# A change to a kernel

A Trainium2 kernel in Tile. Each change is traced through the code before it is run; then its result is given, and at the end why.

## The inputs

From the reference program:

~~~python
D_MODEL = 1024
BATCH = 1
SEQ = 256
DEPTH = 2
ATTN_HEADS = 8
ATTN_KV_HEADS = 2
ATTN_HEAD_DIM = D_MODEL // ATTN_HEADS
ATTN_WIDTH = ATTN_HEADS * ATTN_HEAD_DIM
ATTN_KV_WIDTH = ATTN_KV_HEADS * ATTN_HEAD_DIM
ATTN_ROT_DIM = ATTN_HEAD_DIM // 4
IDX_HEADS = 8
IDX_DIM = 64
IDX_ROT_DIM = IDX_DIM // 4
INDEX_TOPK = 256
Q_BLOCK = 128
ROPE_THETA = 500000.0
GDN_HEADS = 8
GDN_DK = 128
GDN_DV = 128
GDN_QK_WIDTH = GDN_HEADS * GDN_DK
GDN_WIDTH = GDN_HEADS * GDN_DV
GDN_QKV_WIDTH = 2 * GDN_QK_WIDTH + GDN_WIDTH
CONV_K = 4
CHUNK = 64
N_BRANCH = 2
NORM_EPS = 1e-6
IN_SPLITS = [
    ATTN_WIDTH,
    ATTN_KV_WIDTH,
    ATTN_KV_WIDTH,
    ATTN_WIDTH,
    IDX_HEADS * IDX_DIM,
    IDX_DIM,
    IDX_HEADS,
    GDN_QKV_WIDTH,
    GDN_WIDTH,
    GDN_HEADS,
    GDN_HEADS,
    N_BRANCH * D_MODEL,
]
IN_COLS = sum(IN_SPLITS)
IN_SPLIT_IDX = [sum(IN_SPLITS[:i + 1]) for i in range(len(IN_SPLITS) - 1)]
MEM_LEN = 256
MAX_GROUPS = 8
N_BRANCHES = 4
MLA_HEADS = 4
def setup_inputs(seed=0):
    out = dict(first_inputs(seed))
    for name, value in second_inputs(seed + 1).items():
        if name != "x":
            out[name + "_2"] = value
    return out
def setup_inputs(seed=0):
    import zlib
    import numpy as np
    out = dict(_drawn_inputs(seed))
    spreads = {}
    factors = {'norm_gain': 2.796,
     'gdn_norm_gain': 5.653,
     'idx_k_gain': 6.153,
     'final_gain': 2.843,
     'mem_2': 6.915,
     'mla_q_norm_2': 8.0,
     'mla_w_qb_2': 4.566,
     'mla_kv_norm_2': 8.0,
     'mla_w_kvb_2': 3.063,
     'fox_forget_bias_2': 4.296,
     'w_mem_kv_2': 6.401}
    for name, (base, spread) in spreads.items():
        noise = np.random.default_rng([zlib.crc32(name.encode()), seed]).standard_normal(out[name].shape)
        drawn = base * np.exp(spread * noise) if base else spread * noise
        out[name] = __import__('jax').numpy.asarray(drawn.astype(out[name].dtype))
    for name, factor in factors.items():
        out[name] = (out[name] * factor).astype(out[name].dtype)
    return out
~~~

## The kernel

This version passes the check below. Parts that the changes do not touch are left out, as marked.

~~~python
import math
from contextlib import ExitStack
import numpy as np
import concourse.bass as bass
import concourse.tile as tile
from concourse import mybir
from concourse.masks import make_identity
F32 = mybir.dt.float32
F32R = mybir.dt.float32r
I32 = mybir.dt.int32
AF = mybir.ActivationFunctionType
OP = mybir.AluOpType
AX = mybir.AxisListType
PSUM = bass.MemoryType.PSUM
P = 128
D = 1024
NEG = -1.0e30
FILL = -3.0e38
TAKEN = -3.3e38
EPS = 1e-6
LN_EPS = 1e-5
ALPHA = 4.0 ** 0.25
AHEAD = 100
EARLY = 3
ORDER_DSA = """qi*2 q0*2 q1*2 kv*2 s0*4 s1*4 a00*4 a01*4 a10*4 a11*4"""
ORDER_LP = "c*17 lp*5"
ORDER_INV = "inv*6 v*9"
ORDER_GDN = "gdn*9 z*9"
ORDER = """mla mq mq mla sqk sqk mem0 sqk mem1 sqk mla mem0 mem0 mla0 fqk mem1 mem1 mla1 stick fqk mla0 mla0 fqk
 mla1 mla1 fqk fqk bias fv stick fox0 gz fox1 stick gz fox0 fox0 fox1 fox1"""
def _freqs():
    return [(base ** (-np.arange(0, rot, 2) / rot)).astype(np.float32)
            for base, rot in ((500000.0, 32), (500000.0, 16), (10000.0, 32))]
def _plan():
    ar = np.arange
    pad = lambda n: np.full(n, -1)
    plan = {}
    def group(name, l, key, cols, kt=8, sub=None):
        n = len(cols)
        per = max(1, 1024 // n) if sub is None else sub
        pieces = [(k, min(per, kt - k), cols) for k in range(0, kt, per)]
        chunks, cur, size = [], [], 0
        for p in pieces:
            w = p[1] * n
            if size + w > 2048:
                chunks.append(cur)
                cur, size = [], 0
            cur.append(p)
            size += w
        chunks.append(cur)
        plan[key] = [(name, l, c) for c in chunks]
    def cols_b(name, l, key, cols, kt=8):
        tiles = [(0, kt, cols[i:i + P]) for i in range(0, len(cols), P)]
        plan[key] = [(name, l, tiles[i:i + 2]) for i in range(0, len(tiles), 2)]
# ... lines 55 to 71 left out
    c_q, c_kv, k_r, sq, sk, sv, fq, fk, fv, ff, mq, gz, mr = [ar(o[i], o[i + 1]) for i in range(13)]
    h4 = ar(4)[:, None] * 128
    for l in range(2):
        group("w_in_2", l, ("cq", l), np.concatenate([c_q, k_r, ff]))
        group("w_in_2", l, ("ckv", l), np.concatenate([c_kv, sv]))
        group("mla_w_qb_2", l, ("qb", l), ar(384), kt=3)
        group("mla_w_kvb_2", l, ("kvb", l),
              np.concatenate([(h4 + ar(64)).ravel(), (h4 + 64 + ar(64)).ravel()]), kt=2)
        cols_b("w_in_2", l, ("mq", l), mq)
        cols_b("w_in_2", l, ("sqk", l), np.concatenate([sq, sk]))
        cols_b("w_in_2", l, ("fqk", l), np.concatenate([fq, fk, mr]))
        group("w_in_2", l, ("fv", l), fv)
        for j in range(2):
            group("w_in_2", l, ("gz", j, l), gz[512 * j:512 * j + 512])
        group("w_out_2", l, ("wo2", l), ar(1024))
        for n in range(4):
            plan["mu", n, l] = [("w_merge_up_2", l, [(0, 1, ar(1024 * n, 1024 * n + 1024))])]
            plan["wb", n, l] = [(("w_branch_2", n), l, [(0, 2, ar(512)), (0, 2, ar(512, 1024))])]
        cols_b("w_mem_kv_2", l, ("mk", l), ar(256))
        group("w_mem_kv_2", l, ("mv", l), ar(256, 512))
    return plan
def _place(plan):
    at, where = 0, {}
    for key, chunks in plan.items():
        where[key] = []
        for _, _, pieces in chunks:
            f = sum(nk * len(c) for _, nk, c in pieces)
            where[key].append((at, f))
            at += P * f
    return where, at
_PLAN = _plan()
_WHERE, _TOTAL = _place(_PLAN)
def drive(steps, order, keep=()):
    for w in order.split():
        n, _, r = w.partition("*")
        for _ in range(int(r or 1)):
            next(steps[n], None)
    for n, g in steps.items():
        assert n in keep or next(g, None) is None, n
class Kernel:
    def __init__(self, tc, ctx, a, out, stop=4, dump=None):
# ... lines 113 to 115 left out
        pool = lambda name, bufs, **kw: ctx.enter_context(tc.tile_pool(name=name, bufs=bufs, **kw))
# ... lines 117 to 123 left out
        self.dram = pool("dram", 1, space=bass.MemoryType.DRAM)
        self.pm = pool("pm", 4, space=PSUM)
        self.ps = pool("ps", 4, space=PSUM)
    def dbg(self, name, ap):
        if name in self.dump:
            self.nc.sync.dma_start(self.dump[name], ap)
    def fetch(self, key, pools=None):
        nc = self.nc
        got = []
        rawp, hip = pools or (self.raw, self.hl)
        w = self.a["wall"]
        with self.tc.high_priority(offset=self.ahead):
            for (name, l, pieces), (at, f) in zip(_PLAN[key], _WHERE[key]):
                p0 = 0
                for k, nk, cols in pieces:
                    n = nk * len(cols)
                    raw = rawp.tile([P, 1024], F32, name="raw")[:, :n]
                    nc.sync.dma_start(raw, bass.AP(tensor=w.tensor, offset=w.offset + at + P * p0, ap=[[n, P], [1, n]]))
                    hi = hip.tile([P, 1024], F32R, name="hi")[:, :n]
                    lo = hip.tile([P, 1024], F32R, name="lo")[:, :n]
                    nc.scalar.activation(hi, raw, AF.Copy)
                    nc.vector.tensor_tensor(lo, raw, hi.bitcast(F32), op=OP.subtract)
                    v = lambda t: t.rearrange("p (k c) -> p k c", k=nk)
                    got.append((k, nk, len(cols), v(hi), v(lo)))
                    p0 += n
        return got
    def mm3(self, ps, ah, al, wh, wl, first, last):
        m = self.nc.tensor.matmul
        m(ps, ah, wh, start=first, stop=False)
        m(ps, ah, wl, start=False, stop=False)
        m(ps, al, wh, start=False, stop=last)
    def proj_a(self, key, aT, kt=8):
        got = self.fetch(key)
        n = got[0][2]
        ps = [self.pm.tile([P, 512], F32, name="pm")[:, :n] for _ in range(2)]
        for g in got:
            for t in range(2):
                self.piece(ps[t], aT, t, g, kt)
        return ps
    def piece(self, ps, aT, t, g, kt):
        k, nk, _, wh, wl = g
        s = slice(t * P, t * P + P)
        for i in range(nk):
            self.mm3(ps, aT[0][:, k + i, s], aT[1][:, k + i, s], wh[:, i], wl[:, i], k + i == 0, k + i == kt - 1)
    def proj_t(self, keys, aT, kt=8, pools=None):
        got = [self.fetch(k, pools) for k in keys]
        out = [[], []]
        for t in range(2):
            for g in got:
                ps = self.pm.tile([P, 512], F32, name="pm")[:, :g[0][2]]
                for x in g:
                    self.piece(ps, aT, t, x, kt)
                out[t].append(ps)
        return [list(p) for p in zip(*out)]
    def proj_o(self, key, aT):
        got = self.fetch(key)
        ps = [[self.pm.tile([P, 512], F32, name="pm") for _ in range(2)] for _ in range(2)]
        c = [slice(0, 512), slice(512, 1024)]
        def go(gs, t, j):
            for k, _, _, wh, wl in gs:
                s = slice(t * P, t * P + P)
                self.mm3(ps[t][j], aT[0][:, k, s], aT[1][:, k, s], wh[:, 0, c[j]], wl[:, 0, c[j]], k == 0, k == 7)
# ... lines 186 to 193 left out
    def proj_b(self, key, aT):
        ah, al = aT
        for k, nk, _, wh, wl in self.fetch(key):
            ps = self.pm.tile([P, 512], F32, name="pm")[:, :256]
            for i in range(nk):
                self.mm3(ps, wh[:, i], wl[:, i], ah[:, i], al[:, i], i == 0, i == nk - 1)
            yield ps
    def rsqrt(self, dst, src, n):
        v = self.nc.vector
        y = self.tiny.tile([P, 32], F32, name="rs_y")[:, :n]
        if n == 1:
            h = self.tiny.tile([P, 1], F32, name="rs_h")
            q = self.tiny.tile([P, 1], F32, name="rs_q")
# ... lines 207 to 212 left out
        w = self.tiny.tile([P, 32], F32, name="rs_w")[:, :n]
# ... lines 214 to 218 left out
    def small(self, n, name):
        return self.tiny.tile([P, n], F32, name=name)
# ... lines 221 to 238 left out
    def transposes(self, srcs, out_p=P):
        ps = self.ps.tile([P, 4, P], F32, name="ps")
        for i, s in enumerate(srcs):
            self.nc.tensor.transpose(ps[:out_p, i], s, self.ident)
        return ps
    def split(self, ps, hi, lo):
        self.nc.scalar.activation(hi, ps, AF.Copy)
        self.nc.vector.tensor_tensor(lo, ps, hi.bitcast(F32), op=OP.subtract)
    def to_act(self, src, t, aT, kt=8):
        for k in range(0, kt, 4):
            n = min(4, kt - k)
            ps = self.transposes([src[:, (k + i) * P:(k + i + 1) * P] for i in range(n)])
            s = (slice(None), slice(k, k + n), slice(t * P, t * P + P))
            self.split(ps[:, :n], aT[0][s], aT[1][s])
    def act_tiles(self, pool, kt=8, tag="h"):
        return (pool.tile([P, kt, 256], F32R, name=tag + "_hi"), pool.tile([P, kt, 256], F32R, name=tag + "_lo"))
    def wide(self, src, n):
        return bass.AP(tensor=src.tensor, offset=src.offset, ap=[[0, P], [1, n]])
    def start(self):
        nc = self.nc
        self.x = self.xp.tile([P, 2, D], F32, name="x")
        for t in range(2):
            nc.sync.dma_start(self.x[:, t], self.a["x"][t])
        self.ident = self.c.tile([P, P], F32, name="ident")
        make_identity(nc, self.ident)
    def setup(self):
# ... lines 265 to 267 left out
        def load(name, shape, src, pool=c1):
            t = pool.tile(shape, F32, name=name)
            nc.gpsimd.dma_start(t, src)
            return t
        wide = self.wide
        ones = self.ones = c.tile([P, P], F32, name="ones")
        v.memset(ones, 1.0)
        self.up = c.tile([P, P], F32, name="up")
        g.affine_select(out=self.up, in_=ones, pattern=[[1, P]], compare_op=OP.is_ge, fill=0.0, base=0,
                        channel_multiplier=-1)
        self.ntri = c.tile([P, P], F32, name="ntri")
        v.tensor_scalar(self.ntri, ones, -1.0, None, op0=OP.mult)
        self.nones = c.tile([P, P], F32, name="nones")
# ... lines 281 to 283 left out
        self.m8 = c.tile([P, 256], F32, name="m8")
        v.tensor_scalar(self.m8[:, :P], self.up, -8.0, None, op0=OP.mult)
        v.memset(self.m8[:, P:], -8.0)
        self.cm = c.tile([P, 256], F32, name="cm")
# ... lines 288 to 290 left out
        self.Y0 = c1.tile([P, 16, 32], F32, name="Y0")
# ... lines 292 to 297 left out
        pos = c1.tile([P, 2, 2], I32, name="pos")
        nc.gpsimd.dma_start(pos, a["pos"])
        fr = load("freq", [P, 40], wide(a["freq"], 40))
        posf = c1.tile([P, 2, 2], F32, name="posf")
        v.tensor_copy(posf, pos)
        ang = c1.tile([P, 2, 2, 40], F32, name="ang")
# ... lines 304 to 306 left out
        TWO_PI = 2 * math.pi
        n = c1.tile([P, 2, 40], F32, name="ang_n")
# ... lines 309 to 327 left out
        sc = c1.tile([P, 2, 2, 40], F32, name="sincos")
        nc.scalar.activation(sc, ang, AF.Sin)
        self.ropes = []
        for lo, n in ((0, 16), (16, 8), (24, 16)):
            cr = c if lo == 24 else c1
            cc = cr.tile([P, 2, 2 * n], F32, name=f"cos{lo}")
            ss = cr.tile([P, 2, 2 * n], F32, name=f"sin{lo}")
# ... lines 335 to 351 left out
    def gains(self, pool, src, n, tag="gain"):
        t = pool.tile([P, n], F32, name=tag)
        self.nc.sync.dma_start(t, self.wide(src, n))
        return t
    def rope(self, x, table, heads, pool):
        cc, ss, n = table
        v = self.nc.vector
        tmp = pool.tile([P, 2, heads, 2 * n], F32, name="rope_t")
        b = lambda t: t.unsqueeze(2).to_broadcast([P, 2, heads, t.shape[-1]])
        v.tensor_tensor(tmp[..., :n], x[..., n:], b(ss[:, :, :n]), op=OP.mult)
        v.tensor_tensor(tmp[..., n:], x[..., :n], b(ss[:, :, n:]), op=OP.mult)
        v.tensor_tensor(x, x, b(cc), op=OP.mult)
        v.tensor_tensor(x, x, tmp, op=OP.add)
    def rms_rows(self, x, n, t_sum):
        m = t_sum.shape[-1]
        r = self.small(32, "rms_r")[:, :m]
        self.nc.vector.tensor_scalar(r, t_sum, 1.0 / n, EPS, op0=OP.mult, op1=OP.add)
        self.rsqrt(r, r, m)
        return r
    def norm_x(self, pool, gain, inplace=False):
        nc = self.nc
        gain = self.gains(pool, gain, D)
        for t in range(2):
            s2 = self.small(2, "nx_s2")
            ss = self.small(1, "nx_ss")
            h = pool.tile([P, D], F32, name=f"hrow{t}")
# ... lines 378 to 386 left out
    def scoped(self, name, bufs=1, side="left"):
        return self.tc.tile_pool(name=name, bufs=bufs, side=side, reuse_waits="tile")
    def layer1(self, l):
        v, hT = self.nc.vector, self.aT
# ... lines 391 to 395 left out
        with self.scoped("lay") as lay, self.scoped("mix", 2) as mx, ExitStack() as left:
            self.ya = lay.tile([P, 2, D], F32, name="ya")
            self.wb = lay.tile([P, 2, D], F32, name="wb")
            self.kq1 = lay.tile([P, 8, 2, P], F32, name="kq1")
            self.front(l, hT, lay)
            with self.scoped("cv", 2, "right") as cv:
                with self.scoped("kq", 1, "right") as kqp:
                    self.kq0 = kqp.tile([P, 8, 2, P], F32, name="kq0")
# ... lines 404 to 424 left out
    def front(self, l, hT, lay):
        nc, v = self.nc, self.nc.vector
        ps, self.ps_qi = self.proj_t([("x0", l), ("qi", l)], hT)
        x0 = lay.tile([P, 2, 152], F32, name="x0")
# ... lines 429 to 431 left out
        junk = lay.tile([P, 64], F32, name="ki_j")
# ... lines 433 to 440 left out
        self.kiT = lay.tile([P, 256], F32, name="kiT")
        pt = self.transposes([x0[:, t, :128] for t in range(2)])
        nc.scalar.activation(self.kiT, pt[:, :2].rearrange("p a b -> p (a b)"), AF.Copy)
        self.wi = lay.tile([P, 2, 8], F32, name="wi")
        v.tensor_scalar(self.wi, x0[:, :, 128:136], 8.0 ** -0.5 * 64.0 ** -0.5, None, op0=OP.mult)
        self.beta = be = lay.tile([P, 2, 8], F32, name="beta")
# ... lines 447 to 452 left out
        self.g = lay.tile([P, 2, 8], F32, name="g")
        v.tensor_tensor(self.g, sp.rearrange("p (t h) -> p t h", t=2),
                        self.nea[:, l].unsqueeze(1).to_broadcast([P, 2, 8]), op=OP.mult)
        pg = self.ps.tile([P, 4, P], F32, name="ps")
# ... lines 457 to 459 left out
        gcT = lay.tile([16, P], F32, name="gcT")
        nc.scalar.activation(gcT, pg[:16, 1], AF.Copy)
        self.gcd = self.dram.tile([16, P], F32, name="gcd")
        nc.gpsimd.dma_start(self.gcd, gcT)
        self.gc = lay.tile([P, 2, 8], F32, name="gc")
        gcv = self.gc.rearrange("p t h -> p (t h)")
        v.tensor_copy(gcv, pg[:, 0, :16])
        self.ngc = lay.tile([P, 2, 8], F32, name="ngc")
        v.tensor_scalar(self.ngc, self.gc, -1.0, None, op0=OP.mult)
        self.egc = lay.tile([P, 2, 8], F32, name="egc")
        nc.scalar.activation(self.egc, self.gc, AF.Exp)
    def dsa_steps(self, l, hT, dp, dr):
        nc, v = self.nc, self.nc.vector
        qT = dp.tile([P, 8, 256], F32, name="qT")
        kT = dp.tile([P, 2, 256], F32, name="kT")
        va = dp.tile([P, 2, 256], F32, name="va")
        qiT = dp.tile([P, 4, 256], F32, name="qiT")
        masks = [dp.tile([P, P * (t + 1)], F32, name=f"madd{t}") for t in range(2)]
        def turn(src, dst, nb):
            for b in range(0, nb, 2):
                pt = self.transposes([src[:, t, (b + i) * P:(b + i + 1) * P] for i in range(2) for t in range(2)])
                nc.scalar.activation(dst[:, b:b + 2].rearrange("p b t -> p (b t)"),
                                     pt.rearrange("p a b -> p (a b)"), AF.Copy)
        def proj(key):
            ps = self.ps_qi if key == "qi" else self.proj_a((key, l), hT)
            rows = dr.tile([P, 2, 512], F32, name="rows")
# ... lines 486 to 500 left out
        def index(t):
            nk = P * (t + 1)
            sc = dr.tile([P, 256], F32, name="sc")[:, :nk]
            per = 4 // (t + 1)
            for h0 in range(0, 8, 2 * per):
                pts = [self.ps.tile([P, 4, P], F32, name="ps").rearrange("p a b -> p (a b)") for _ in range(2)]
# ... lines 507 to 511 left out
                for o in range(2):
                    rl = dr.tile([P, 512], F32, name="relu")
# ... lines 514 to 535 left out
        def att(t, kv):
            def out(po, rden):
                y = self.ya[:, t, kv * 512:kv * 512 + 512].rearrange("p (h d) -> p h d", h=4)
                for h in range(4):
                    nc.scalar.activation(y[:, h], po[:, h], AF.Copy, scale=rden[:, h:h + 1])
            yield from self.attend(t, [qT[:, kv * 4 + i] for i in range(4)], [kT[:, kv]] * 4, [masks[t]] * 4,
                                   P ** -0.5, [va[:, :, kv * P:kv * P + P]] * 4, P, dr, out)
        steps = {k: proj(k) for k in ("qi", "q0", "q1", "kv")}
# ... lines 544 to 548 left out
    def logits(self, groups, q, k, nk):
        tiles = [self.ps.tile([P, 4, P], F32, name="ps").rearrange("p a b -> p (a b)") for _ in groups]
        for i in range(len(groups[0])):
            for g, hs in enumerate(groups):
                self.nc.tensor.matmul(tiles[g][:, i * nk:i * nk + nk], q(hs[i]), k(hs[i]), start=True, stop=True)
        return [(hs, [t[:, i * nk:i * nk + nk] for i in range(len(hs))]) for hs, t in zip(groups, tiles)]
    def attend(self, t, q, k, add, scale, val, dv, rp, out):
        nc, v = self.nc, self.nc.vector
        nk = P * (t + 1)
        p = rp.tile([P, 4, 256], F32, name="p")
# ... lines 559 to 570 left out
    def weigh(self, nt, p, val, dv, den, rp, out):
        nc, v = self.nc, self.nc.vector
        rden = self.small(4, "at_r")
        v.reciprocal(rden, den)
        pT = rp.tile([P, 2, 4, P], F32, name="pT")
        for kt in range(nt):
            pt = self.transposes([p[:, h, kt * P:kt * P + P] for h in range(4)])
            if kt:
                v.tensor_copy(pT[:, kt], pt)
            else:
                nc.scalar.activation(pT[:, kt], pt, AF.Copy)
        yield
        po = self.ps.tile([P, 4, P], F32, name="ps")
        for h in range(4):
            for kt in range(nt):
                nc.tensor.matmul(po[:, h, :dv], pT[:, kt, h], val[h][:, kt], start=kt == 0, stop=kt == nt - 1)
        out(po[:, :, :dv], rden)
        yield
    def gdn_kq(self, l, hT, cv, lay):
        nc, v = self.nc, self.nc.vector
        self.kqs = lay.tile([P, 2, 8, 2], F32, name="kqs")
        for i, ps in enumerate(self.conv_silu(l, hT, cv, range(16))):
# ... lines 593 to 598 left out
            if h % 2:
                pt = self.transposes(pair)
                sq = cv.tile([P, P], F32, name="sq")
# ... lines 602 to 605 left out
        kk = lay.tile([P, 2, 8, 2], F32, name="kk")
# ... lines 607 to 611 left out
        self.bkv = lay.tile([P, 2, 8], F32, name="bkv")
        self.bk2 = lay.tile([P, 2, 8], F32, name="bk2")
        self.nbke = lay.tile([P, 2, 8], F32, name="nbke")
# ... lines 615 to 617 left out
    def conv_silu(self, l, hT, cv, which):
# ... lines 619 to 621 left out
        got = []
        key = ("qkvb", l)
        for (chunk, wh) in list(zip(_PLAN[key], _WHERE[key]))[todo[0] // 2:todo[-1] // 2 + 1]:
            _PLAN["tmp"], _WHERE["tmp"] = [chunk], [wh]
            for ps in self.proj_b("tmp", hT):
# ... lines 627 to 629 left out
                cx = cv.tile([P, 256], F32, name="conv_x", bufs=3)
                with self.tc.high_priority(offset=self.ahead):
                    nc.scalar.activation(cx, ps, AF.Copy)
                    y = cv.tile([P, 256], F32, name="conv")
# ... lines 634 to 637 left out
                def write(dst, y=y):
                    th = cv.tile([P, 256], F32, name="th")
                    nc.scalar.activation(th, y, AF.Tanh, scale=0.5)
                    n = 256 // len(dst)
                    for i, d in enumerate(dst):
                        s = slice(i * n, i * n + n)
                        v.scalar_tensor_tensor(d, th[:, s], 1.0, y[:, s], op0=OP.add, op1=OP.mult)
                yield write
    def gdn_lp(self, l, gp, gr):
        nc, v, g = self.nc, self.nc.vector, self.nc.gpsimd
        self.L = gp.tile([P, 16, P], F32, name="L")
        self.PT = gp.tile([P, 16, P], F32, name="PT")
        self.T = gp.tile([P, 16, P], F32, name="T")
        self.kd0 = gp.tile([P, 8, P], F32, name="kd0")
        g.memset(self.T, 0.0)
        for c, kq in enumerate((self.kq0, self.kq1)):
            for hg in range(2):
                rb = gr.tile([P, 4, P], F32, name="rb")
                src = self.gcd[c * 8 + hg * 4:c * 8 + hg * 4 + 4]
                nc.gpsimd.dma_start(rb, bass.AP(tensor=src.tensor, offset=src.offset, ap=[[0, P], [P, 4], [1, P]]))
                d4 = gr.tile([P, 4, P], F32, name="d4")
# ... lines 659 to 665 left out
                else:
                    er = gr.tile([P, 4, P], F32, name="er")
                    nc.scalar.activation(er, rb, AF.Exp)
                dl = gr.tile([P, 4, P], F32, name="dl")
                dq = gr.tile([P, 4, P], F32, name="dq")
# ... lines 671 to 674 left out
                for i in range(0, 4, 2):
                    pg = self.ps.tile([P, 4, P], F32, name="ps")
# ... lines 677 to 689 left out
    def gdn_inv(self, l, gp):
        nc, v = self.nc, self.nc.vector
        LX = gp.tile([P, 32, 32], F32, name="LX")
        Y = gp.tile([P, 16, 32], F32, name="Y")
        tmp = gp.tile([P, 16, 32], F32, name="Yt")
        Ld = self.dram.tile([4, 16, 32, 32], F32, name="Ld")
        Yd = self.dram.tile([P, 16, 32], F32, name="Yd")
# ... lines 697 to 720 left out
    def gdn_v(self, l, hT, gp, gr):
        nc, v = self.nc, self.nc.vector
        self.R = gp.tile([P, 2, 8, P], F32, name="R")
        vs = None
        for i, write in enumerate(self.conv_silu(l, hT, gr, range(16, 24))):
            if i % 2 == 0:
                vs = gr.tile([P, 2, 256], F32, name="vs")
# ... lines 728 to 733 left out
    def gdn(self, l, gp, gr):
        nc, v = self.nc, self.nc.vector
        S = gp.tile([P, 8, P], F32, name="S")
        self.gdn_out = []
        mm = nc.tensor.matmul
        for c in range(2):
            for hg in range(2):
                h4 = slice(hg * 4, hg * 4 + 4)
                heads = [(i, hg * 4 + i, c * 8 + hg * 4 + i) for i in range(4)]
                pt = self.ps.tile([P, 4, P], F32, name="ps")
                for i, h, ch in heads:
                    mm(pt[:, i], self.L[:, ch], self.T[:, ch], start=True, stop=True)
                mt = gr.tile([P, 4, P], F32, name="mt")
                nc.scalar.activation(mt, pt, AF.Copy)
                if c == 1:
                    pt = self.ps.tile([P, 4, P], F32, name="ps")
# ... lines 750 to 754 left out
                pt = self.ps.tile([P, 4, P], F32, name="ps")
                for i, h, ch in heads:
                    mm(pt[:, i], self.T[:, ch], self.R[:, c, h], start=True, stop=True)
                y = gr.tile([P, 4, P], F32, name="sy")
# ... lines 759 to 761 left out
                for it in range(3):
                    pt = self.ps.tile([P, 4, P], F32, name="ps")
                    for i, h, ch in heads:
                        mm(pt[:, i], mt[:, i], x[:, i], start=True, stop=True)
                    x = gr.tile([P, 4, P], F32, name="sx")
                    v.tensor_tensor(x, y, pt, op=OP.subtract)
                if c == 0:
                    pt = self.ps.tile([P, 4, P], F32, name="ps")
# ... lines 770 to 772 left out
                po = self.ps.tile([P, 4, P], F32, name="ps")
# ... lines 774 to 779 left out
                junk = gr.tile([P, P], F32, name="o_j")
# ... lines 781 to 794 left out
    def mix(self, l, hT, mx):
        nc, v = self.nc, self.nc.vector
        gg = self.gg[:, l].unsqueeze(1).to_broadcast([P, 4, P])
        for zk, gk in (("zb", "g1"), ("za", "g0")):
            for j in range(2):
                us = []
                for t, ps in enumerate(self.proj_a((zk, j, l), hT)):
                    th = mx.tile([P, 512], F32, name="mth")
                    u = mx.tile([P, 512], F32, name="mu")
# ... lines 804 to 807 left out
                for t, ps in enumerate(self.proj_a((gk, j, l), hT)):
                    th = mx.tile([P, 512], F32, name="mth")
# ... lines 810 to 823 left out
    def memory(self, l):
        nc = self.nc
        with self.scoped("memp", 1, "right") as mp:
            mT = (mp.tile([P, 8, 256], F32R, name="mem_hi"), mp.tile([P, 8, 256], F32R, name="mem_lo"))
            for t in range(2):
                m = mp.tile([P, D], F32, name=f"mem{t}")
# ... lines 830 to 832 left out
            self.mk = self.memo.tile([P, 2, 256], F32, name="mk")
            self.mv = self.memo.tile([P, 2, 256], F32, name="mv")
# ... lines 835 to 838 left out
    def layer2(self, l, last):
        nc, v, tc = self.nc, self.nc.vector, self.tc
        hT = self.aT
# ... lines 842 to 845 left out
        with self.scoped("mgd") as mgd, ExitStack() as inner:
            self.merged = mgd.tile([P, 2, D], F32, name="merged")
            self.lay = lay = inner.enter_context(self.scoped("lay2"))
            us = [lay.tile([P, 512], F32, name=f"zu{i}") for i in range(4)]
            yb = [lay.tile([P, 2, 256], F32, name=f"y{n}") for n in (2, 1, 0, 3)]
            yb = [yb[2], yb[1], yb[0], yb[3]]
            mr = (lay.tile([P, 256], F32R, name="mr_hi"), lay.tile([P, 256], F32R, name="mr_lo"))
            self.rp = rp = inner.enter_context(self.scoped("rp2", 2))
            sbp = inner.enter_context(self.scoped("sbp", 1, "right"))
            with ExitStack() as mla:
                bq = lay.tile([P, 10, 256], F32, name="bq")
                fv = lay.tile([P, 2, 256], F32, name="fv")
                mlp = mla.enter_context(self.scoped("mlp", 1, "right"))
                def turned(key, first):
                    for i, ps in enumerate(self.proj_b((key, l), hT), first):
                        if i < 10:
                            nc.scalar.activation(bq[:, i], ps, AF.Copy)
                        else:
                            self.split(ps, mr[0], mr[1])
                        yield
                def fox_v():
                    for t, ps in enumerate(self.proj_a(("fv", l), hT)):
                        nc.scalar.activation(fv[:, t], ps, AF.Copy)
                    yield
                def gates():
                    mla.close()
                    self.mg = inner.enter_context(self.scoped("mg", 1, "right"))
                    for j in range(2):
                        for t, ps in enumerate(self.proj_a(("gz", j, l), hT)):
                            th = self.mg.tile([P, 512], F32, name="t512")
                            nc.scalar.activation(th, ps, AF.Tanh, scale=0.5)
                            v.scalar_tensor_tensor(us[2 * j + t], th, 1.0, ps, op0=OP.add, op1=OP.mult)
                        yield
# ... lines 879 to 881 left out
                def mla_att(t):
                    yield from self.soft(t, [self.mqT[:, h] for h in range(4)], [self.mkT[:, h] for h in range(4)],
                                         [self.cm[:, P - t * P:]] * 4, 96.0 ** -0.5, vals(self.mvv), yb[0])
                steps = {
# ... lines 886 to 894 left out
                    "mla1": mla_att(1),
                    "stick": self.stick(l, heads(1), heads(2), yb[1], sbp),
                    "bias": self.fox_bias(l, sbp),
                }
                for t in range(2):
                    steps[f"fox{t}"] = self.fox(t, heads(3), heads(4), vals(fv), yb[2])
                drive(steps, ORDER)
                self.merge(l, yb, us, mr, self.mg, rp)
            inner.close()
            with self.scoped("mT2", 1) as mp:
                for t in range(2):
                    self.to_act(self.merged[:, t], t, self.aT)
                ys = self.proj_o(("wo2", l), self.aT)
                lg = self.gains(mp, self.a["ln_gain_2"][l], D)
                lb = self.gains(mp, self.a["ln_bias_2"][l], D, "lnb")
                for t in range(2):
# ... lines 911 to 918 left out
                    h = mp.tile([P, D], F32, name="hrow")
# ... lines 920 to 928 left out
    def mla_in(self, l, pre, rp):
        nc, v, lay = self.nc, self.nc.vector, self.lay
        Sq = AF.Square
        qg = rp.tile([P, 384], F32, name="qg")
        kg = rp.tile([P, 256], F32, name="kg")
        nc.gpsimd.dma_start(qg, self.wide(self.a["mla_q_norm_2"][l], 384))
        nc.gpsimd.dma_start(kg, self.wide(self.a["mla_kv_norm_2"][l], 256))
        cqT = (rp.tile([P, 3, 256], F32R, name="cq_hi"), rp.tile([P, 3, 256], F32R, name="cq_lo"))
        ckT = (rp.tile([P, 2, 256], F32R, name="ck_hi"), rp.tile([P, 2, 256], F32R, name="ck_lo"))
        kr = lay.tile([P, 2, 36], F32, name="kr")
        self.sv = lay.tile([P, 2, 256], F32, name="sv")
        rows = []
        for key, n, gain, cT, pss in (("cq", 384, qg, cqT, pre[0]), ("ckv", 256, kg, ckT, pre[1])):
            for t, ps in enumerate(pss):
                ss = self.small(1, "cq_ss")
                row = rp.tile([P, n], F32, name=f"{key}_row{t}")
# ... lines 945 to 949 left out
                r = self.rms_rows(None, n, ss)
                v.scalar_tensor_tensor(row, ps[:, :n], r, gain, op0=OP.mult, op1=OP.mult)
                rows.append((row, t, cT, n // P))
        yield
        for r in rows:
            self.to_act(*r)
        y = self.small(8, "f_y")
        yv = y.rearrange("p (t h) -> p t h", t=2)
        v.tensor_tensor(yv, kr[:, :, 32:36], self.fb[:, l].unsqueeze(1).to_broadcast([P, 2, 4]), op=OP.add)
        sp = self.softplus(y, 8, -1.0)
        self.lf = lay.tile([P, 2, 4], F32, name="lf")
        v.tensor_scalar(self.lf.rearrange("p t h -> p (t h)"), sp, -1.0, None, op0=OP.mult)
        pe = kr[:, :, :32].unsqueeze(2)
        self.rope(pe, self.ropes[2], 1, rp)
        q = rp.tile([P, 2, 384], F32, name="mq")
        for t, ps in enumerate(self.proj_a(("qb", l), cqT, 3)):
# ... lines 966 to 968 left out
        k = rp.tile([P, 2, 384], F32, name="mk")
        kv = k.rearrange("p t (h d) -> p t h d", h=4)
        self.mvv = lay.tile([P, 2, 256], F32, name="mvv")
        for t, ps in enumerate(self.proj_a(("kvb", l), ckT, 2)):
# ... lines 973 to 977 left out
        self.mqT = lay.tile([96, 4, 256], F32, name="mqT")
        self.mkT = lay.tile([96, 4, 256], F32, name="mkT")
        for src, dst in ((qv, self.mqT), (kv, self.mkT)):
            for h in (0, 2):
                pt = self.transposes([src[:, t, h + i] for i in range(2) for t in range(2)], 96)
                nc.scalar.activation(dst[:, h:h + 2].rearrange("p h t -> p (h t)"),
                                     pt[:96].rearrange("p a b -> p (a b)"), AF.Copy)
    def soft(self, t, q, k, add, scale, val, y):
        def out(po, rden):
            self.nc.vector.tensor_tensor(y[:, t].rearrange("p (h d) -> p h d", h=4), po,
                                         rden.unsqueeze(2).to_broadcast([P, 4, 64]), op=OP.mult)
        return self.attend(t, q, k, add, scale, val, 64, self.rp, out)
    def memory_att(self, t, q, y):
        nc, v, rp = self.nc, self.nc.vector, self.rp
        mk, mv = self.mk, self.mv
        k = [mk[64 * (h % 2):64 * (h % 2) + 64, h // 2] for h in range(4)]
        p = rp.tile([P, 4, 256], F32, name="p")
# ... lines 995 to 1005 left out
        def out(po, rden):
            v.tensor_tensor(y[:, t].rearrange("p (h d) -> p h d", h=4), po,
                            rden.unsqueeze(2).to_broadcast([P, 4, 64]), op=OP.mult)
        yield
        yield from self.weigh(2, p, [mv[:, :, h * 64:h * 64 + 64] for h in range(4)], 64, den, rp, out)
    def fox_bias(self, l, sbp):
        nc, v, lay = self.nc, self.nc.vector, sbp
        mm = nc.tensor.matmul
        lf = self.lf
        pc = self.ps.tile([P, 4, P], F32, name="ps")
        mm(pc[:, 0, :4], self.m8[:, :P], lf[:, 0], start=True, stop=True)
        mm(pc[:, 0, 4:8], self.m8[:, P:], lf[:, 0], start=True, stop=False)
        mm(pc[:, 0, 4:8], self.m8[:, :P], lf[:, 1], start=False, stop=True)
        cq = lay.tile([P, 2, 4], F32, name="cq")
        v.tensor_scalar(cq.rearrange("p t h -> p (t h)"), pc[:, 0, :8], -1.0, None, op0=OP.mult)
        self.fad = ad = [lay.tile([P, 4, 128], F32, name="fad0"), lay.tile([P, 4, 256], F32, name="fad1")]
        for h in range(4):
            pb = self.ps.tile([P, 4, P], F32, name="ps").rearrange("p a b -> p (a b)")
            b = [lf[:, t, h:h + 1].to_broadcast([P, P]) for t in range(2)]
            mm(pb[:, :256], b[0], self.m8, start=True, stop=False)
            mm(pb[:, P:256], b[1], self.m8[:, :P], start=False, stop=True)
            for t in range(2):
                v.scalar_tensor_tensor(ad[t][:, h], pb[:, :P * (t + 1)], cq[:, t, h:h + 1], self.cm[:, P - t * P:],
                                       op0=OP.add, op1=OP.add)
        yield
    def fox(self, t, q, k, val, y):
        yield from self.soft(t, q, k, [self.fad[t][:, h] for h in range(4)], 0.125, val, y)
    def stick(self, l, q, k, y, sbp):
        nc, v, g, lay = self.nc, self.nc.vector, self.nc.gpsimd, sbp
        mm = nc.tensor.matmul
        z = lay.tile([P, 4, 384], F32, name="sbz")
        e = lay.tile([P, 4, 384], F32, name="sbe")
        for h in range(4):
            pz = self.ps.tile([P, 4, P], F32, name="ps").rearrange("p a b -> p (a b)")
# ... lines 1040 to 1044 left out
        nc.scalar.activation(e, e, AF.Ln, bias=1.0)
        v.scalar_tensor_tensor(e, z, 0.0, e, op0=OP.max, op1=OP.add)
        def strict(tile_):
            for s in (slice(0, P), slice(256, 384)):
                g.affine_select(out=tile_[:, :, s], in_=tile_[:, :, s], pattern=[[0, 4], [1, P]],
                                compare_op=OP.is_gt, fill=0.0, base=0, channel_multiplier=-1)
        strict(e)
        yield
        for h in range(4):
            pz = self.ps.tile([P, 4, P], F32, name="ps").rearrange("p a b -> p (a b)")
# ... lines 1055 to 1060 left out
        for t in range(2):
            po = self.ps.tile([P, 4, P], F32, name="ps")
            for h in range(4):
                hs = slice(h * 64, h * 64 + 64)
                mm(po[:, h, :64], z[:, h, t * P:t * P + P], self.sv[:, 0, hs], start=True, stop=t == 0)
                if t:
                    mm(po[:, h, :64], z[:, h, 256:], self.sv[:, 1, hs], start=False, stop=True)
            nc.scalar.activation(y[:, t].rearrange("p (h d) -> p h d", h=4), po[:, :, :64], AF.Copy)
    def merge(self, l, yb, us, mr, mg, rp):
        nc, v = self.nc, self.nc.vector
        mrT = (mr[0].unsqueeze(1), mr[1].unsqueeze(1))
        first = True
        for n in (3, 0, 1, 2):
            tgs = []
            (_, _, _, wh, wl), = self.fetch(("mu", n, l))
            for j in range(2):
                tg = mg.tile([P, 2, 512], F32, name="tg", bufs=3)
                tgs.append(tg)
                for t in range(2):
                    ps = self.pm.tile([P, 512], F32, name="pm")
                    s = slice(t * P, t * P + P)
                    c = slice(j * 512, j * 512 + 512)
                    self.mm3(ps, mr[0][:, s], mr[1][:, s], wh[:, 0, c], wl[:, 0, c], True, True)
                    nc.scalar.activation(tg[:, t], ps, AF.Tanh, scale=0.5)
            y = yb[n]
            for t in range(2):
                u = us[(n // 2) * 2 + t][:, (n % 2) * 256:(n % 2) * 256 + 256]
                v.tensor_tensor(y[:, t], y[:, t], u, op=OP.mult)
            yT = (mg.tile([P, 2, 256], F32R, name="y_hi"), mg.tile([P, 2, 256], F32R, name="y_lo"))
            for t in range(2):
                self.to_act(y[:, t], t, yT, 2)
            got = self.fetch(("wb", n, l))
            for t in range(2):
                for j, (_, _, _, wh, wl) in enumerate(got):
                    ps = self.pm.tile([P, 512], F32, name="pm")
                    s = slice(t * P, t * P + P)
                    for k in range(2):
                        self.mm3(ps, yT[0][:, k, s], yT[1][:, k, s], wh[:, k], wl[:, k], k == 0, k == 1)
                    m = self.merged[:, t, j * 512:j * 512 + 512]
                    if first:
                        v.scalar_tensor_tensor(m, tgs[j][:, t], 1.0, ps, op0=OP.add, op1=OP.mult)
                    else:
                        tmp = mg.tile([P, 512], F32, name="t512")
                        v.scalar_tensor_tensor(tmp, tgs[j][:, t], 1.0, ps, op0=OP.add, op1=OP.mult)
                        v.tensor_tensor(m, m, tmp, op=OP.add)
            first = False
    def run(self):
        nc = self.nc
        self.start()
        with self.scoped("c1") as self.c1:
            for l in range(min(2, self.stop)):
                self.layer1(l)
        if self.stop > 2:
            with self.scoped("nrm", 1) as nrm:
                for t, h in self.norm_x(nrm, self.a["final_gain"], True):
                    pass
            with self.scoped("memo", 1) as memo:
                self.memo = memo
                for l in range(self.stop - 2):
                    self.layer2(l, l == self.stop - 3)
        else:
            for t in range(2):
                nc.sync.dma_start(self.out[t], self.x[:, t])
def body(tc, a, out, **kw):
    with ExitStack() as ctx:
        Kernel(tc, ctx, a, out, **kw).run()
# ... lines 1127 to 1129 left out
    for key, chunks in _PLAN.items():
# ... lines 1131 to 1156 left out
def kernel(**inputs):
    import concourse.bacc as bacc
    from concourse.bass_utils import run_bass_kernel_spmd
    nc = bacc.Bacc("TRN2", target_bir_lowering=False, num_devices=1)
    arrays = {f"in_{k}": v for k, v in pack(inputs).items()}
    args = {k[3:]: nc.dram_tensor(k, v.shape, mybir.dt.from_np(v.dtype), kind="ExternalInput").ap()
            for k, v in arrays.items()}
    out = nc.dram_tensor("out_0", (2, P, D), F32, kind="ExternalOutput").ap()
    with tile.TileContext(nc) as tc:
        body(tc, args, out)
    r = run_bass_kernel_spmd(nc, [arrays], core_ids=[0])
    return r.results[0]["out_0"].reshape(1, 256, D)
~~~

## The check

Each version is built for the chip and then run in the instruction-level simulator with its race detector on. The run must end, and the outputs must be finite and agree with the reference within bounds. A version can fail by a data race, a semaphore race, a deadlock, NaN or inf, wrong values, a read of memory that it has not written, or a refusal by the build. The simulator fills memory that was never written with NaN and refuses most reads of bytes that still belong to an earlier tile. Tile gives a tile its slot at its first write; tiles of one tag take their slots in the order in which the code first writes them, while other ready work may be reordered; a deadlock over slots is found when the kernel is built.

## Change 1, to the kernel above

~~~diff
--- before.py
+++ after.py
@@ -26,8 +26,8 @@
 ORDER_LP = "c*17 lp*5"
 ORDER_INV = "inv*6 v*9"
 ORDER_GDN = "gdn*9 z*9"
-ORDER = """mla mq mq mla sqk sqk mem0 sqk mem1 sqk mla mem0 mem0 mla0 fqk mem1 mem1 mla1 stick fqk mla0 mla0 fqk
- mla1 mla1 fqk fqk bias fv stick fox0 gz fox1 stick gz fox0 fox0 fox1 fox1"""
+ORDER = """mla mq mq mla mq mla bias sqk sqk mem0 sqk mem1 sqk mla mem0 mem0 mla0 gz mem1 mem1 mla1 stick gz m3
+ mla0 mla0 fqk mla1 mla1 fqk bias m3*2 m0 fqk fqk fv stick m0*2 fox0 fox1 stick m1*3 fox0 fox0 fox1 fox1 m2*3"""
 def _freqs():
     return [(base ** (-np.arange(0, rot, 2) / rot)).astype(np.float32)
             for base, rot in ((500000.0, 32), (500000.0, 16), (10000.0, 32))]
@@ -77,9 +77,9 @@
         group("mla_w_qb_2", l, ("qb", l), ar(384), kt=3)
         group("mla_w_kvb_2", l, ("kvb", l),
               np.concatenate([(h4 + ar(64)).ravel(), (h4 + 64 + ar(64)).ravel()]), kt=2)
-        cols_b("w_in_2", l, ("mq", l), mq)
+        cols_b("w_in_2", l, ("mq", l), np.concatenate([mq, mr]))
         cols_b("w_in_2", l, ("sqk", l), np.concatenate([sq, sk]))
-        cols_b("w_in_2", l, ("fqk", l), np.concatenate([fq, fk, mr]))
+        cols_b("w_in_2", l, ("fqk", l), np.concatenate([fq, fk]))
         group("w_in_2", l, ("fv", l), fv)
         for j in range(2):
             group("w_in_2", l, ("gz", j, l), gz[512 * j:512 * j + 512])
@@ -857,11 +857,11 @@
                 fv = lay.tile([P, 2, 256], F32, name="fv")
                 mlp = mla.enter_context(self.scoped("mlp", 1, "right"))
                 def turned(key, first):
-                    for i, ps in enumerate(self.proj_b((key, l), hT), first):
-                        if i < 10:
-                            nc.scalar.activation(bq[:, i], ps, AF.Copy)
+                    for i, ps in enumerate(self.proj_b((key, l), hT)):
+                        if key == "mq" and i == 2:
+                            self.split(ps, mr[0], mr[1])
                         else:
-                            self.split(ps, mr[0], mr[1])
+                            nc.scalar.activation(bq[:, first + i], ps, AF.Copy)
                         yield
                 def fox_v():
                     for t, ps in enumerate(self.proj_a(("fv", l), hT)):
@@ -898,8 +898,10 @@
                 }
                 for t in range(2):
                     steps[f"fox{t}"] = self.fox(t, heads(3), heads(4), vals(fv), yb[2])
+                for n in range(4):
+                    u = [us[(n // 2) * 2 + t][:, (n % 2) * 256:(n % 2) * 256 + 256] for t in range(2)]
+                    steps[f"m{n}"] = self.merge(l, n, yb[n], u, mr, n == 3)
                 drive(steps, ORDER)
-                self.merge(l, yb, us, mr, self.mg, rp)
             inner.close()
             with self.scoped("mT2", 1) as mp:
                 for t in range(2):
@@ -953,6 +955,7 @@
         yield
         for r in rows:
             self.to_act(*r)
+        yield
         y = self.small(8, "f_y")
         yv = y.rearrange("p (t h) -> p t h", t=2)
         v.tensor_tensor(yv, kr[:, :, 32:36], self.fb[:, l].unsqueeze(1).to_broadcast([P, 2, 4]), op=OP.add)
@@ -1009,24 +1012,30 @@
         yield
         yield from self.weigh(2, p, [mv[:, :, h * 64:h * 64 + 64] for h in range(4)], 64, den, rp, out)
     def fox_bias(self, l, sbp):
-        nc, v, lay = self.nc, self.nc.vector, sbp
+        nc, v = self.nc, self.nc.vector
         mm = nc.tensor.matmul
         lf = self.lf
         pc = self.ps.tile([P, 4, P], F32, name="ps")
         mm(pc[:, 0, :4], self.m8[:, :P], lf[:, 0], start=True, stop=True)
         mm(pc[:, 0, 4:8], self.m8[:, P:], lf[:, 0], start=True, stop=False)
         mm(pc[:, 0, 4:8], self.m8[:, :P], lf[:, 1], start=False, stop=True)
-        cq = lay.tile([P, 2, 4], F32, name="cq")
+        cq = sbp.tile([P, 2, 4], F32, name="cq")
         v.tensor_scalar(cq.rearrange("p t h -> p (t h)"), pc[:, 0, :8], -1.0, None, op0=OP.mult)
-        self.fad = ad = [lay.tile([P, 4, 128], F32, name="fad0"), lay.tile([P, 4, 256], F32, name="fad1")]
-        for h in range(4):
-            pb = self.ps.tile([P, 4, P], F32, name="ps").rearrange("p a b -> p (a b)")
-            b = [lf[:, t, h:h + 1].to_broadcast([P, P]) for t in range(2)]
-            mm(pb[:, :256], b[0], self.m8, start=True, stop=False)
-            mm(pb[:, P:256], b[1], self.m8[:, :P], start=False, stop=True)
-            for t in range(2):
-                v.scalar_tensor_tensor(ad[t][:, h], pb[:, :P * (t + 1)], cq[:, t, h:h + 1], self.cm[:, P - t * P:],
-                                       op0=OP.add, op1=OP.add)
+        pr = pc[:4, 2:].rearrange("p a b -> p (a b)")
+        mm(pr, lf[:, 0], self.m8, start=True, stop=False)
+        mm(pr[:, P:], lf[:, 1], self.m8[:, :P], start=False, stop=True)
+        row = sbp.tile([4, 256], F32, name="frow")
+        nc.scalar.activation(row, pr, AF.Copy)
+        rd = self.dram.tile([4, 256], F32, name="frow_d")
+        nc.gpsimd.dma_start(rd, row)
+        rows = sbp.tile([P, 4, 256], F32, name="frows")
+        nc.gpsimd.dma_start(rows, bass.AP(tensor=rd.tensor, offset=rd.offset, ap=[[0, P], [256, 4], [1, 256]]))
+        yield
+        self.fad = [sbp.tile([P, 4, 128], F32, name="fad0"), rows]
+        for t in range(2):
+            for h in range(4):
+                v.scalar_tensor_tensor(self.fad[t][:, h], rows[:, h, :P * (t + 1)], cq[:, t, h:h + 1],
+                                       self.cm[:, P - t * P:], op0=OP.add, op1=OP.add)
         yield
     def fox(self, t, q, k, val, y):
         yield from self.soft(t, q, k, [self.fad[t][:, h] for h in range(4)], 0.125, val, y)
@@ -1066,44 +1075,41 @@
                 if t:
                     mm(po[:, h, :64], z[:, h, 256:], self.sv[:, 1, hs], start=False, stop=True)
             nc.scalar.activation(y[:, t].rearrange("p (h d) -> p h d", h=4), po[:, :, :64], AF.Copy)
-    def merge(self, l, yb, us, mr, mg, rp):
-        nc, v = self.nc, self.nc.vector
-        mrT = (mr[0].unsqueeze(1), mr[1].unsqueeze(1))
-        first = True
-        for n in (3, 0, 1, 2):
-            tgs = []
-            (_, _, _, wh, wl), = self.fetch(("mu", n, l))
-            for j in range(2):
-                tg = mg.tile([P, 2, 512], F32, name="tg", bufs=3)
-                tgs.append(tg)
-                for t in range(2):
-                    ps = self.pm.tile([P, 512], F32, name="pm")
-                    s = slice(t * P, t * P + P)
-                    c = slice(j * 512, j * 512 + 512)
-                    self.mm3(ps, mr[0][:, s], mr[1][:, s], wh[:, 0, c], wl[:, 0, c], True, True)
-                    nc.scalar.activation(tg[:, t], ps, AF.Tanh, scale=0.5)
-            y = yb[n]
+    def merge(self, l, n, y, u, mr, first):
+        nc, v = self.nc, self.nc.vector
+        mg = self.mg
+        yT = (mg.tile([P, 2, 256], F32R, name="y_hi", bufs=2), mg.tile([P, 2, 256], F32R, name="y_lo", bufs=2))
+        for t in range(2):
+            v.tensor_tensor(y[:, t], y[:, t], u[t], op=OP.mult)
+            self.to_act(y[:, t], t, yT, 2)
+        yield
+        tgs = []
+        (_, _, _, wh, wl), = self.fetch(("mu", n, l))
+        for j in range(2):
+            tg = mg.tile([P, 2, 512], F32, name="tg", bufs=3)
+            tgs.append(tg)
             for t in range(2):
-                u = us[(n // 2) * 2 + t][:, (n % 2) * 256:(n % 2) * 256 + 256]
-                v.tensor_tensor(y[:, t], y[:, t], u, op=OP.mult)
-            yT = (mg.tile([P, 2, 256], F32R, name="y_hi"), mg.tile([P, 2, 256], F32R, name="y_lo"))
-            for t in range(2):
-                self.to_act(y[:, t], t, yT, 2)
-            got = self.fetch(("wb", n, l))
-            for t in range(2):
-                for j, (_, _, _, wh, wl) in enumerate(got):
-                    ps = self.pm.tile([P, 512], F32, name="pm")
-                    s = slice(t * P, t * P + P)
-                    for k in range(2):
-                        self.mm3(ps, yT[0][:, k, s], yT[1][:, k, s], wh[:, k], wl[:, k], k == 0, k == 1)
-                    m = self.merged[:, t, j * 512:j * 512 + 512]
-                    if first:
-                        v.scalar_tensor_tensor(m, tgs[j][:, t], 1.0, ps, op0=OP.add, op1=OP.mult)
-                    else:
-                        tmp = mg.tile([P, 512], F32, name="t512")
-                        v.scalar_tensor_tensor(tmp, tgs[j][:, t], 1.0, ps, op0=OP.add, op1=OP.mult)
-                        v.tensor_tensor(m, m, tmp, op=OP.add)
-            first = False
+                ps = self.pm.tile([P, 512], F32, name="pm")
+                s = slice(t * P, t * P + P)
+                c = slice(j * 512, j * 512 + 512)
+                self.mm3(ps, mr[0][:, s], mr[1][:, s], wh[:, 0, c], wl[:, 0, c], True, True)
+                nc.scalar.activation(tg[:, t], ps, AF.Tanh, scale=0.5)
+        yield
+        got = self.fetch(("wb", n, l))
+        for t in range(2):
+            for j, (_, _, _, wh, wl) in enumerate(got):
+                ps = self.pm.tile([P, 512], F32, name="pm")
+                s = slice(t * P, t * P + P)
+                for k in range(2):
+                    self.mm3(ps, yT[0][:, k, s], yT[1][:, k, s], wh[:, k], wl[:, k], k == 0, k == 1)
+                m = self.merged[:, t, j * 512:j * 512 + 512]
+                if first:
+                    v.scalar_tensor_tensor(m, tgs[j][:, t], 1.0, ps, op0=OP.add, op1=OP.mult)
+                else:
+                    tmp = mg.tile([P, 512], F32, name="t512")
+                    v.scalar_tensor_tensor(tmp, tgs[j][:, t], 1.0, ps, op0=OP.add, op1=OP.mult)
+                    v.tensor_tensor(m, m, tmp, op=OP.add)
+        yield
     def run(self):
         nc = self.nc
         self.start()
~~~

### Trace

**Step 1. Hunks.**
- `ORDER`: gates and biases move earlier, `mr` comes out of `mq`, and merges `m0`..`m3` become steps.
- `_plan`: `mq` gains the `mr` columns and `fqk` loses them.
- `turned`: selects `mr` by key and `i == 2`; otherwise `bq[:, first + i]`.
- steps: four `merge` generators replace the call after `drive`.
- `mla_in`: one `yield` more, after `to_act`.
- `fox_bias`: per-head matmuls become two 4-row matmuls in `pc`'s bank, a DRAM bounce `frow_d`, broadcast `frows`, in-place `fad[1]`.
- `merge`: three segments per branch; `y_hi`/`y_lo` get `bufs=2`.

**Step 2. Column plan.** `cols_b` cuts 128-column tiles with `kt=8`, so each is 8·128 = 1024 columns, the width of `raw`. The old `i < 10` rule put two `mq`, four `sqk` and four `fqk` blocks in `bq`, then `mr` as block 10. Now `mq` has tiles 0, 1, 2 in chunks of two and one, and `proj_b` yields three times; i=2 is `mr`, split into full [P,256] tiles. `fqk` yields four. With the old starts, `first + i` equals the old enumerated index. The dictionary passing those starts is partly left out, but it is unchanged. `pack` is left out; `_WHERE` is derived from the same `_PLAN`.

**Step 3. Counts in the order.**
- `mq` 3, `sqk` 4, `fqk` 1+1+2 = 4, `gz` 2.
- `mem0` and `mem1` 3 each, `mla0` and `mla1` 3 each, `fox0` and `fox1` 3 each, `stick` 3, as before.
- `mla` 4, one more for the added yield. `bias` 2 for its two yields.
- each `m` 3 for its three segments.

Could an `m` read a branch before it is complete? `m3` starts after the third `mem1`: `memory_att`'s printed yield plus two in `weigh` make `out` run in call three. `m0` starts after the third `mla1`, and `m2` after the third `fox1`. Yields in `attend` are partly left out, but `weigh` ends it in the passing rhythm of three calls.

`m1` follows the third `stick`. One yield is printed and lines 1055 to 1060 are left out; one hidden yield there puts the write of `y` in call three. The old order tolerated a fourth segment through `drive`'s extra `next`, so this rests partly on unseen lines, though three calls fit three segments. The branch mapping 3=memory, 0=mla, 1=stick, 2=fox agrees with `yb[0]`, `yb[1]`, `yb[2]` in the printed steps.

**Step 4. Names before use.** `self.lf` is needed by `bias`, which runs after `mla` call three. Call one ends at the first yield and call two at the new one. Call three runs through `softplus` and the write of `self.lf`, with every line from the yield to that write printed except the helper's body. So `lf` exists. `self.fad` is read in `fox` at its first `next`, after the second `bias`, and `fad` is set there. `self.mg` is read in `merge` at the first `m3`, after both `gz`, which set it and all four `us`. `mr` is written at `mq` call three, long before `m3`. The old `mla` needed three calls before `mla0`; the new one gets four before `mla0`, so `mqT` and `mkT` are complete.

**Step 5. `pc`'s bank.** `ps` is [P,4,128] fp32, one 2 KiB bank. Columns 0..7 hold the cumulative sums; `pr` is partitions 0..3, columns 256..511. Does `mm(pr, ..., start=True)` destroy columns 4..7? The PSUM page of the Trainium skill says such a matmul clears bits, not data, over bank and quadrant, and columns 4..7 had their last accumulation before it in code. TensorE matmuls start and complete in program order, and all write the one `pc` tile.

The next matmul writes `pr[:, P:]`, columns 384..511, whose bits the first set, so it adds. Result: row h, column n is Σ lf0·m8 plus, for n≥128, Σ lf1·m8[:, :P]: exactly the old `pb`, formerly repeated on every partition. The vector read of columns 0..7 shares the bank with these writes; the tile's same-bank tracking between two engines serializes them.

Operands: stationary [128,4], moving [128,256], output [4,256], within one bank. ScalarE may read PSUM and write `row` in SBUF. That closes the arithmetic.

**Step 6. DRAM bounce.** `row` [4,256] goes to `rd`, then is read with `[[0, P], [256, 4], [1, 256]]`: partition broadcast, head stride 256, contiguous; this matches `rows` [P,4,256]. Is the read ordered after the write? The DMA page says queue order does not do it; a completion wait is needed. `rd` is a pool tile and the read names `rd.tensor`, so Tile tracks the access and sets the wait. `gdn_lp` reads `gcd` through a `bass.AP` in the same form, there from a slice. Whether an unsliced tile carries `.tensor` and `.offset` is not printed, though tiles are used as access patterns elsewhere (`rearrange`, `unsqueeze`, `shape`).

**Step 7. In-place bias.** The outer loop is t. For t=0, heads 0..3 read `rows[:, h, :128]` into `fad0`. For t=1, output and input are both `rows[:, h, :256]` at identical addresses, so no partial overlap. Running t=1 first would spoil t=0; the loop order prevents it.

**Step 8. Fetch slots.** The danger: a generator holds fetched pieces while another fetches. Third `mq` piece: between `mq` calls only `mla` call two runs, and its segment has `to_act` alone, without a fetch. `sqk`: the four calls enclose only memory steps.

`fqk` fetches four; after its second call, `m3*2` fetches one `mu` and two `wb` pieces with two `fqk` pieces unread. With three `hl` slots, `wb`'s second piece would need a `fqk` piece whose matmul has a later `pm` tile: a cycle. The bufs line is left out. But `front` calls `proj_t([("x0", l), ("qi", l)], hT)` on the default pools: `x0` gives two pieces; `qi` with 512 columns gives four; t=1 rereads all six, so `hl` may hold five pieces or more, though this does not give the count. If it holds five, two held plus one and two fits. The cycle then does not arise.

**Step 9. Other slots.** `tg` bufs 3: m3 takes two, m0 two; the fourth waits for m3's third segment, earlier in code. `y_hi` with two buffers: each merge finishes before the next-but-one begins. `p` in `rp`, two buffers: mem0, mem1, then mla0 after mem0 is done, mla1 after mem1, then fox pair after both. `pc` and the merge `pm` tiles are drained within their segments.

**Step 10. Pools.** `gates` closes `mlp` after `mla` call four, so its projections are over; `mlp` is on top of `sbp`, and `mg` takes its place. `stick` now makes `sbz` after `mg` is open; the old code made it with `mlp` open above `sbp`, so `sbp` is not sealed by a pool above it. Growth: about 4 KiB in `mg`, 1 KiB in `sbp`; the total cannot be formed from the printed lines.

**Step 11. Merge values.** `first` is n == 3, whose third segment precedes m0's; others add through `t512`. Slices of `us` and weights match the removed code.

**Step 12. Weighing.** No printed line gives a fault. Residual doubts are space, the hidden stick yields and `rd.tensor`. The riskiest access is the broadcast read of `frow_d`, closed by tile tracking through `tensor=rd.tensor`. The forecast is a pass.

Verdict before the run: it passes the check (chance of passing: 80 in 100).

### Result

The version passed the check.

## Why change 1 passed

A near version read memory that it had not written, or went out of bounds:

~~~text
RuntimeError: Attempt to read data for sbuf tensor zu2_7348 (id: 1155) accessed memory that's potentially conflicting with
  - wb_3644 (line 398, 
~~~

From that version to this one:

~~~diff
--- before.py
+++ after.py
@@ -27,6 +27,6 @@
 ORDER_INV = "inv*6 v*9"
 ORDER_GDN = "gdn*9 z*9"
-ORDER = """mla mq mq mla mq mla bias sqk sqk mem0 sqk mem1 sqk mla mem0 mem0 mla0 gz mem1 mem1 mla1 stick m3
- gz mla0 mla0 fqk mla1 mla1 fqk bias m3*2 m0 fqk fqk fv stick m0*2 fox0 fox1 stick m1*3 fox0 fox0 fox1 fox1 m2*3"""
+ORDER = """mla mq mq mla mq mla bias sqk sqk mem0 sqk mem1 sqk mla mem0 mem0 mla0 gz mem1 mem1 mla1 stick gz m3
+ mla0 mla0 fqk mla1 mla1 fqk bias m3*2 m0 fqk fqk fv stick m0*2 fox0 fox1 stick m1*3 fox0 fox0 fox1 fox1 m2*3"""
 def _freqs():
     return [(base ** (-np.arange(0, rot, 2) / rot)).astype(np.float32)
~~~

The weak place is the first segment of `m3`. Its operand is `us[(n // 2) * 2 + t][:, ...]`, so n = 3 reads `us[2]` and `us[3]`, the tiles named `zu2` and `zu3`. Only `gates` writes them, through `us[2 * j + t]`: the first `gz` (j = 0) fills `us[0]` and `us[1]`, the second (j = 1) fills `us[2]` and `us[3]`.

The passing `ORDER` has `stick gz m3`, so both `gz` calls are traced before the read. The near version has `stick m3` and only then `gz`. The read of `zu2` then comes in code order before any write, so there is no producer to wait for. The message names `zu2_7348` as conflicting with `wb_3644`, which fits the tile `self.wb` that `layer1` makes: the bytes still belonged to it. The reading instruction is likely `v.tensor_tensor(y[:, t], y[:, t], u[t], op=OP.mult)`, since the message names the tensor, not the instruction.

The rule that decides comes from the check's text and the message: most reads of bytes that still belong to an earlier tile are refused. In the kernel before the change, `self.merge` ran after `drive`, hence after both `gz` steps.

On a chip. No chip run of this version is shown, and a pass in the simulator leaves that open.

The trace in hindsight. Step 4 decided it: `self.mg` and "all four `us`" are set by both `gz` before the first `m3`, which is the order the near version broke. Step 12 named the `frow_d` broadcast as the riskiest access instead; the near run shows the `us` read was the more fragile one. 

The pass settles for the simulator the doubts on space, on `rd.tensor` and on the call in which `stick` writes its branch. Step 3 rested on unseen lines of `stick`, step 8 on an unseen buffer count, and step 10 on a total that could not be formed.

To carry over. When a block that ran after all steps is split into scheduled steps, work out for each one which element of every shared list it reads, and which call of the producing generator writes that element, then compare both positions in the order string.
